# A change to a kernel

A Trainium2 kernel in Tile. Each change is traced through the code before it is run; then its result is given, and at the end why.

## The inputs

From the reference program:

~~~python
D_MODEL = 1024
BATCH = 1
SEQ = 256
DEPTH = 2
CHUNK = 64
EPS = 1e-6
F_MIN = 1e-6
DKA = 128
HA = D_MODEL // DKA
WA = HA * DKA
HB = 8
DKB = D_MODEL // HB
DVB = 2 * DKB
WB_QK = HB * DKB
WB_V = HB * DVB
ROPE_BASE = 10000.0
RET_GN_EPS = 1e-5
NC = 64
HC = D_MODEL // NC
WC = HC * NC
W_LORA = 64
A_LORA = 64
RWKV_GN_EPS = 64e-5
C_SHIFT = 3 * WC + 2 * W_LORA + 2 * A_LORA
IN_SIZES = (WA, WA, WA, WA, WA,
            WB_QK, WB_QK, WB_V, WB_V,
            C_SHIFT, WC,
            3 * D_MODEL)
IN_OFFSETS = tuple(int(v) for v in np.cumsum(IN_SIZES)[:-1])
N_IN = int(sum(IN_SIZES))
kernel_name = "hybrid_hgrn2_retention_rwkv7_bidir"
_first_inputs = setup_inputs
_narrow_inputs = setup_inputs
~~~

The reference program's inputs, by name, type and shape:

~~~text
x: float32 [1, 256, 1024]
norm_g: float32 [2, 1024]
w_in: float32 [2, 1024, 18688]
hgrn_lb_logits: float32 [2, 2, 1024]
hgrn_norm_g: float32 [2, 8, 128]
ret_norm_g: float32 [2, 8, 256]
ret_norm_b: float32 [2, 8, 256]
rwkv_mu: float32 [2, 2, 3328]
rwkv_w0: float32 [2, 2, 1024]
rwkv_w_lora_b: float32 [2, 2, 64, 1024]
rwkv_a0: float32 [2, 2, 1024]
rwkv_a_lora_b: float32 [2, 2, 64, 1024]
rwkv_k_k: float32 [2, 1024]
rwkv_k_a: float32 [2, 1024]
rwkv_r_k: float32 [2, 1024]
rwkv_ln_g: float32 [2, 16, 64]
rwkv_ln_b: float32 [2, 16, 64]
w_branch_a: float32 [2, 1024, 1024]
w_branch_b: float32 [2, 2048, 1024]
w_branch_c: float32 [2, 1024, 1024]
w_out: float32 [2, 1024, 1024]
final_norm_g: float32 [1024]
~~~

## The kernel

This version passes the check below.

~~~python
import math
from contextlib import ExitStack
import concourse.bass as bass
import concourse.tile as tile
from concourse import mybir
from concourse._compat import with_exitstack
F32 = mybir.dt.float32
F32R = mybir.dt.float32r
U32 = mybir.dt.uint32
AF = mybir.ActivationFunctionType
ALU = mybir.AluOpType
AX = mybir.AxisListType
L = 2
D = 1024
T = 256
NIN = 18688
KT = D // 128
NBLK = 93
PB = {"pj": 2, "c": 3, "s": 2, "ab": 1}
KAPPA = math.exp(-0.5)
CLAMP = -80.0
_PCOLS = (("norm_g", 8), ("lb", 32), ("hg", 8), ("rg", 16), ("rb", 16), ("mu", 52), ("w0", 16),
          ("a0", 16), ("kk", 8), ("ka", 8), ("rk", 8), ("lng", 8), ("lnb", 8))
PO = {}
_o = 0
for _n, _c in _PCOLS:
    PO[_n] = _o
    _o += _c
NP = _o
_CCOLS = (("ident", 128), ("bones", 128), ("cent", 128), ("ones", 128), ("masku", 448), ("istack", 64),
          ("r128", 256), ("r64", 512), ("cos", 256), ("sin", 256),
          ("m32", 128), ("m16", 128), ("m8", 128), ("mlt", 128), ("mgt", 128), ("eps", 8))
CO = {}
_o = 0
for _n, _c in _CCOLS:
    CO[_n] = (_o, _o + _c)
    _o += _c
NCST = _o
BK = {}
def _blocks():
    r = [("codes", "w_in", 0, [(11264 + 3072, 256)])]
    for p in range(8):
        r.append((("rk", p), "w_in", 0, [(11264 + 128 * p, 128), (11264 + 1024 + 128 * p, 128)]))
        r.append((("vg", p), "w_in", 0, [(11264 + 2048 + 128 * p, 128), (14592 + 128 * p, 128)]))
    for p in range(4):
        for n, o in (("aff", 1024), ("afb", 2048), ("aq", 0), ("ai", 3072), ("ag", 4096)):
            r.append(((n, p), "w_in", 0, [(o + 256 * p, 256)]))
    for p in range(4):
        r.append((("bq", p), "w_in", 0, [(5120 + 256 * p, 256)]))
        r.append((("bk", p), "w_in", 0, [(6144 + 256 * p, 256)]))
        for h in (2 * p, 2 * p + 1):
            r.append((("bv", h), "w_in", 0, [(7168 + 256 * h, 256)]))
            r.append((("bg", h), "w_in", 0, [(9216 + 256 * h, 256)]))
    for b in range(4):
        c = 256 * b
        for m in range(3):
            r.append((("mg", m, b), "w_in", 0, [(15616 + 1024 * m + c, 256)]))
        r.append((("wa", b), "w_branch_a", 0, [(c, 256)]))
        r.append((("wb0", b), "w_branch_b", 0, [(c, 256)]))
        r.append((("wb1", b), "w_branch_b", 1024, [(c, 256)]))
        r.append((("wc", b), "w_branch_c", 0, [(c, 256)]))
    for b in range(4):
        r.append((("wo", b), "w_out", 0, [(256 * b, 256)]))
    return r
for _i, _b in enumerate(_blocks()):
    BK[_b[0]] = _i
assert len(BK) == NBLK
@with_exitstack
def trunk(ctx: ExitStack, tc, x, wb, pp, lora, cst, gtab, winit, fng, out, parts="ABCT", layers=L, dbg=None):
    nc = tc.nc
    V, S, G, PE = nc.vector, nc.scalar, nc.gpsimd, nc.tensor
    keep = ctx.enter_context(tc.tile_pool(name="keep", bufs=1))
    wp = ctx.enter_context(tc.tile_pool(name="wp", bufs=1))
    ps = ctx.enter_context(tc.tile_pool(name="ps", bufs=1, space=bass.MemoryType.PSUM))
    dr = ctx.enter_context(tc.tile_pool(name="dr", bufs=2, space=bass.MemoryType.DRAM))
    S.preload_act_table_set("natural_log_exp_and_others")
    C = keep.tile([128, NCST], F32, name="cst")
    nc.sync.dma_start(C, cst)
    def cc(n):
        a, b = CO[n]
        return C[:, a:b]
    ident = cc("ident")
    eo = CO["eps"][0]
    EPS = {v: C[:, eo + i:eo + i + 1] for i, v in enumerate((1e-6, 1e-12, 1e-5, 64e-5))}
    P_ = []
    for l in range(L):
        t = keep.tile([128, NP], F32, name=f"pp{l}")
        nc.sync.dma_start(t, pp[l])
        P_.append(t)
    h_hi = keep.tile([128, KT, T], F32R, name="h_hi")
    h_lo = keep.tile([128, KT, T], F32R, name="h_lo")
    DP = []
    for l in range(L):
        d = keep.tile([128, 26 + 8 + 8], F32, name=f"dp{l}")
        p = P_[l]
        mu = p[:, PO["mu"]:PO["mu"] + 52]
        V.tensor_add(d[:, 0:26], mu[:, 0:26], mu[:, 26:52])
        V.tensor_scalar(d[:, 0:26], d[:, 0:26], -1.0, 1.0, op0=ALU.mult, op1=ALU.add)
        V.tensor_scalar(d[:, 26:34], p[:, PO["kk"]:PO["kk"] + 8], -1.0, None, op0=ALU.mult)
        V.tensor_scalar(d[:, 34:42], p[:, PO["ka"]:PO["ka"] + 8], -1.0, 1.0, op0=ALU.mult, op1=ALU.add)
        DP.append(d)
    lb = keep.tile([128, L, 16], F32, name="lb")
    omlb = keep.tile([128, L, 16], F32, name="omlb")
    lgt = P_[0][:, PO["lb"]:PO["lb"] + 32].rearrange("p (l c) -> p l c", l=L)
    mx = keep.tile([128, 16], F32, name="lbmx")
    sm = keep.tile([128, 16], F32, name="lbsm")
    V.tensor_max(mx, lgt[:, 0], lgt[:, 1])
    for l in range(L):
        V.tensor_sub(lb[:, l], lgt[:, l], mx)
    S.activation(lb, lb, AF.Exp)
    V.tensor_add(sm, lb[:, 0], lb[:, 1])
    V.reciprocal(sm, sm)
    for l in range(L):
        V.tensor_mul(lb[:, l], lb[:, l], sm)
    V.tensor_add(lb[:, 1], lb[:, 0], lb[:, 1])
    V.tensor_sub(lb[:, 1], lb[:, 1], lb[:, 0])
    V.tensor_sub(lb[:, 0], lb[:, 0], lb[:, 0])
    V.tensor_scalar(omlb, lb, -1.0, 1.0, op0=ALU.mult, op1=ALU.add)
    def load_w(l, key):
        his, los = [], []
        for h in range(2):
            raw = wp.tile([128, 4, 256], F32, tag="wr", bufs=4, name="wr")
            nc.sync.dma_start(raw, wb[2 * (l * NBLK + BK[key]) + h])
            hi = wp.tile([128, 4, 256], F32R, tag="wh", bufs=3, name="wh")
            S.copy(hi, raw)
            lo = wp.tile([128, 4, 256], F32R, tag="wl", bufs=3, name="wl")
            V.tensor_sub(lo[:, 0:3], raw[:, 0:3], hi[:, 0:3].bitcast(F32))
            G.tensor_sub(lo[:, 3], raw[:, 3], hi[:, 3].bitcast(F32))
            his += [hi[:, k] for k in range(4)]
            los += [lo[:, k] for k in range(4)]
        return his, los
    def feat_mm(o, W, f, h, first=True, last=True):
        (whi, wlo), (hhi, hlo) = W, h
        n = 0
        for k in range(KT):
            for a, b in ((whi, hhi), (whi, hlo), (wlo, hhi)):
                PE.matmul(o, a[k][:, f * 128:(f + 1) * 128], b[:, k, :],
                          start=(first and n == 0), stop=(last and n == 3 * KT - 1))
                n += 1
    def tok_mm(o, W, t, h):
        (whi, wlo), (hhi, hlo) = W, h
        n = 0
        for k in range(KT):
            for a, b in ((hhi, whi), (hlo, whi), (hhi, wlo)):
                PE.matmul(o, a[:, k, t * 128:(t + 1) * 128], b[k], start=(n == 0), stop=(n == 3 * KT - 1))
                n += 1
    def proj(l, key, tok=False):
        W = load_w(l, key)
        o = ps.tile([128, 2, 256], F32, tag="pj", bufs=PB["pj"], name="pj")
        for f in range(2):
            (tok_mm if tok else feat_mm)(o[:, f], W, f, (h_hi, h_lo))
        return o
    def sigmoid_(t, scale=1.0):
        S.activation(t, t, AF.Exp, scale=-scale)
        S.activation(t, t, AF.Ln, bias=1.0)
        S.activation(t, t, AF.Exp, scale=-1.0)
    def rsqrt(o, i, eps, scale=1.0):
        S.activation(o, i, AF.Ln, bias=EPS[eps], scale=scale)
        S.activation(o, o, AF.Exp, scale=-0.5)
    def silu_from(pool, src, shape, tag, tmp, bufs=1, tb=1):
        g = pool.tile(shape, F32, tag=tag, bufs=bufs, name=tag)
        s = pool.tile(shape, F32, tag=tmp, bufs=tb, name=tmp)
        V.tensor_scalar(g, src, CLAMP, None, op0=ALU.max)
        S.activation(s, g, AF.Exp, scale=-1.0)
        S.activation(s, s, AF.Ln, bias=1.0)
        S.activation(s, s, AF.Exp, scale=-1.0)
        G.tensor_mul(g, g, s)
        return g
    def norm_T(l, xs, pool):
        ss = pool.tile([128, 2], F32, tag="n_ss", bufs=1, name="n_ss")
        rs = pool.tile([128, 2], F32, tag="n_rs", bufs=1, name="n_rs")
        xn = pool.tile([128, 2, D], F32, tag="n_xn", bufs=1, name="n_xn")
        for t in range(2):
            S.activation(xn[:, t], xs[:, t], AF.Square, accum_out=ss[:, t:t + 1])
        rsqrt(rs, ss, 1e-6, scale=1.0 / D)
        for t in range(2):
            V.tensor_scalar(xn[:, t], xs[:, t], rs[:, t:t + 1], None, op0=ALU.mult)
        for k2 in range(KT // 2):
            o = ps.tile([128, 2, 256], F32, tag="pj", bufs=PB["pj"], name="pj")
            for j in range(2):
                k = 2 * k2 + j
                for t in range(2):
                    PE.transpose(o[:, j, t * 128:(t + 1) * 128], xn[:, t, k * 128:(k + 1) * 128], ident)
            for j in range(2):
                k = 2 * k2 + j
                g = P_[l][:, PO["norm_g"] + k:PO["norm_g"] + k + 1]
                S.activation(h_hi[:, k], o[:, j], AF.Copy, scale=g)
                V.scalar_tensor_tensor(h_lo[:, k], o[:, j], g, h_hi[:, k].bitcast(F32),
                                       op0=ALU.mult, op1=ALU.subtract)
    pers = {}
    def c_setup(pool):
        def zero(name, shape):
            t = pool.tile(shape, F32, name=name)
            G.memset(t, 0.0)
            pers[name] = t
        for n in ("KI", "abd", "bbd", "kbd", "vtbd"):
            zero(n, [128, 4, 128])
        for n in ("w32", "a21"):
            zero(n, [128, 8, 128])
        for i in range(3):
            zero(f"qp{i}", [128, 2, 128])
        for i in range(2):
            zero(f"st{i}", [128, 128])
        G.tensor_copy(pers["KI"][:, :, 64:128], cc("istack")[:, None, :].to_broadcast([128, 4, 64]))
    cnt = {"qp": 0, "st": 0}
    def rev(ap):
        return ap[:, ::-1]
    def shift(l, src, ft, pool, tag, bufs=1):
        t = pool.tile([128, T], F32, tag=tag, bufs=bufs, name=tag)
        mu = PO["mu"]
        S.activation(t, src, AF.Copy, scale=DP[l][:, ft:ft + 1])
        V.scalar_tensor_tensor(t[:, 1:T], src[:, 0:T - 1], P_[l][:, mu + ft:mu + ft + 1], t[:, 1:T],
                               op0=ALU.mult, op1=ALU.add)
        V.scalar_tensor_tensor(t[:, 0:T - 1], src[:, 1:T], P_[l][:, mu + 26 + ft:mu + 27 + ft], t[:, 0:T - 1],
                               op0=ALU.mult, op1=ALU.add)
        return t
    def c_codes(l, pool):
        o = proj(l, "codes")
        cw = shift(l, o[:, 0], 24, pool, "c_cw")
        ca = shift(l, o[:, 1], 25, pool, "c_ca")
        V.tensor_scalar(cw, cw, -40.0, None, op0=ALU.max)
        sigmoid_(cw, 2.0)
        V.tensor_scalar(cw, cw, 2.0, -1.0, op0=ALU.mult, op1=ALU.add)
        return cw, ca
    def c_prep(l, p, codes, pool):
        st = {}
        pr = P_[l]
        def col(n, i):
            return pr[:, PO[n] + i:PO[n] + i + 1]
        o1 = proj(l, ("rk", p))
        r = shift(l, o1[:, 0], p, pool, "c_r")
        k = shift(l, o1[:, 1], 8 + p, pool, "c_k")
        o2 = proj(l, ("vg", p))
        v = shift(l, o2[:, 0], 16 + p, pool, "c_v")
        st["g"] = silu_from(pool, o2[:, 1], [128, T], "c_g", "c_tmp", bufs=2, tb=3)
        sq = pool.tile([128, T], F32, tag="c_tmp", bufs=3, name="c_sq")
        S.activation(sq, k, AF.Square, scale=col("kk", p))
        pk = ps.tile([128, 2, 256], F32, tag="c", bufs=PB["c"], name="c_pk")
        PE.matmul(pk[:, 0], cc("bones"), sq, start=True, stop=True)
        rsqrt(sq, pk[:, 0], 1e-12)
        nkk = pool.tile([128, T], F32, tag="c_nkk", bufs=1, name="c_nkk")
        V.scalar_tensor_tensor(nkk, k, DP[l][:, 26 + p:27 + p], sq, op0=ALU.mult, op1=ALU.mult)
        lt = pool.tile([128, 4, 128], F32, tag="c_lt", bufs=1, name="c_lt")
        nc.sync.dma_start(lt, lora[l, p])
        xw = pool.tile([128, 4, T], F32, tag="c_xw", bufs=1, name="c_xw")
        for i, n in enumerate(("w0", "a0")):
            o = ps.tile([128, 2, 256], F32, tag="c", bufs=PB["c"], name="c_lo")
            for d in range(2):
                PE.matmul(o[:, d], lt[:, 2 * i + d], codes[i], start=True, stop=True)
            for d in range(2):
                src = rev(o[:, d]) if d else o[:, d]
                V.tensor_scalar(xw[:, 2 * i + d], src, col(n, 8 * d + p), CLAMP, op0=ALU.add, op1=ALU.max)
        sigmoid_(xw)
        ep = pool.tile([128, 2, T], F32, tag="c_ep", bufs=1, name="c_ep")
        V.tensor_tensor_scan(ep.rearrange("p d t -> p (d t)"), cc("r64"), xw[:, 0:2].rearrange("p d t -> p (d t)"),
                             0.0, ALU.mult, ALU.add)
        em = pool.tile([128, 8, 65], F32, tag="c_em", bufs=1, name="c_em")
        G.memset(em[:, :, 0:1], 1.0)
        S.activation(em[:, :, 1:65], ep.rearrange("p d (c t) -> p (d c) t", t=64), AF.Exp, scale=-KAPPA)
        S.activation(ep, ep, AF.Exp, scale=KAPPA)
        a = xw[:, 2:4]
        uu = pool.tile([128, 2, T], F32, tag="c_uu", bufs=1, name="c_uu")
        V.tensor_scalar(uu, a, col("ka", p), DP[l][:, 34 + p:35 + p], op0=ALU.mult, op1=ALU.add)
        us = pool.tile([128, T], F32, tag="c_tmp", bufs=3, name="c_us")
        V.tensor_add(us, uu[:, 0], rev(uu[:, 1]))
        rkk = pool.tile([128, T], F32, tag="c_tmp", bufs=3, name="c_rkk")
        V.scalar_tensor_tensor(rkk, r, col("rk", p), k, op0=ALU.mult, op1=ALU.mult)
        G.tensor_mul(us, us, rkk)
        PE.matmul(pk[:, 1], cc("bones"), us, start=True, stop=True)
        bon = pool.tile([128, T], F32, tag="c_bon", bufs=1, name="c_bon")
        V.tensor_mul(bon, pk[:, 1], v)
        st["bon"] = bon
        KI, abd, bbd, kbd, vtbd = (pers[n] for n in ("KI", "abd", "bbd", "kbd", "vtbd"))
        for d in range(2):
            V.tensor_mul(uu[:, d], uu[:, d], rev(k) if d else k)
        G.tensor_mul(xw[:, 2:4], a, ep)
        Z, vb = [], []
        for d in range(2):
            zf = pool.tile([128, 4 * 576 + 64], F32, tag="c_Z", bufs=4, name="c_Z")
            z = zf[:, 0:2304].rearrange("p (c k) -> p c k", k=576)
            al = zf[:, 64:2368].rearrange("p (c k) -> p c k", k=576)[:, :, 512:576]
            Z.append(z)
            def ch(ap):
                return (rev(ap) if d else ap).rearrange("p (c t) -> p c t", t=64)
            emd = em[:, 4 * d:4 * d + 4]
            V.tensor_mul(KI[:, :, 0:64], uu[:, d].rearrange("p (c t) -> p c t", t=64),
                         ep[:, d].rearrange("p (c t) -> p c t", t=64))
            V.tensor_mul(al, ch(nkk), emd[:, :, 0:64])
            V.tensor_mul(z[:, :, 448:512], ch(r), emd[:, :, 1:65])
            G.tensor_mul(z[:, :, 512:576], cc("istack")[:, None, :].to_broadcast([128, 4, 64]),
                         emd[:, :, 64:65].to_broadcast([128, 4, 64]))
            aed = xw[:, 2 + d].rearrange("p (c t) -> p c t", t=64)
            for h in range(2):
                q = slice(64 * h, 64 * h + 64)
                V.scalar_tensor_tensor(bbd[q, :, q], ch(nkk)[q], -1.0, aed[q], op0=ALU.mult, op1=ALU.mult)
                V.tensor_copy(kbd[q, :, q], KI[q, :, 0:64])
                V.tensor_copy(abd[q, :, q], al[q])
                V.tensor_copy(vtbd[q, :, q], ch(v)[q])
            o = ps.tile([128, 4, 128], F32, tag="c", bufs=PB["c"], name="c_vt")
            for c in range(4):
                PE.transpose(o[:, c], vtbd[:, c], ident)
            t = pool.tile([128, 4, 128], F32, tag="c_vb", bufs=3, name="c_vb")
            S.copy(t, o)
            vb.append(t)
            for c in range(4):
                o = ps.tile([128, 448], F32, tag="c", bufs=PB["c"], name="c_p1")
                PE.matmul(o[:, 0:192], bbd[:, c], zf[:, 576 * c + 448:576 * c + 640], start=True, stop=True)
                PE.matmul(o[:, 192:320], abd[:, c], KI[:, c], start=True, stop=True)
                PE.matmul(o[:, 320:448], kbd[:, c], z[:, c, 448:576], start=True, stop=True)
                V.tensor_mul(z[:, c, 0:448], o, cc("masku"))
        st["Z"], st["vb"] = Z, vb
        return st
    def c_solve(l, p, st, pool):
        Z = st["Z"]
        s1 = dr.tile([4, 8, 32, 32], F32, tag="s1", name="s1")
        for hb in range(4):
            b = hb % 2
            for d in range(2):
                nc.sync.dma_start(s1[hb, 4 * d:4 * d + 4].rearrange("u j i -> j u i"),
                                  Z[d][32 * hb:32 * hb + 32, :, 128 + 32 * b:160 + 32 * b])
        M = pool.tile([128, 32, 32], F32, tag="c_M", bufs=1, name="c_M")
        for q in range(4):
            nc.sync.dma_start(M[32 * q:32 * q + 32], s1.rearrange("h u j i -> (h u) j i"))
        G.memset(M.rearrange("p j i -> p (j i)")[:, 0:1024:33], 1.0)
        W = pool.tile([128, 8, 32], F32, tag="c_W", bufs=1, name="c_W")
        nc.sync.dma_start(W, winit.rearrange("p (c i) -> p c i", i=32))
        for i in range(1, 32):
            n = i // 4 + 1
            tp = pool.tile([128, 8, 32], F32, tag="c_tp", bufs=2, name="c_tp")
            G.tensor_mul(tp[:, 0:n, 0:i + 1], W[:, 0:n, 0:i + 1],
                         M[:, None, 0:i + 1, i].to_broadcast([128, n, i + 1]))
            V.tensor_reduce(W[:, 0:n, i], tp[:, 0:n, 0:i + 1], axis=AX.X, op=ALU.add)
        s2 = dr.tile([32, 8, 4, 32], F32, tag="s2", name="s2")
        for q in range(4):
            nc.sync.dma_start(s2[:, :, q], W[32 * q:32 * q + 32])
        st["s2"] = s2
    def c_scan(l, p, st, pool, ydst):
        Z, vb, s2 = st["Z"], st["vb"], st["s2"]
        s2v = s2.rearrange("(h u) c q i -> h (c q) u i", h=4)
        w, a = pers["w32"], pers["a21"]
        for hb in range(4):
            nc.sync.dma_start(w[32 * hb:32 * hb + 32, :, 32 * hb:32 * hb + 32], s2v[hb])
        for h in range(2):
            for d in range(2):
                G.tensor_scalar(a[64 * h:64 * h + 32, 4 * d:4 * d + 4, 64 * h + 32:64 * h + 64],
                                Z[d][64 * h:64 * h + 32, :, 160:192], 1.0, None, op0=ALU.mult)
        oc = [ps.tile([128, 4, 128], F32, tag="s", bufs=PB["s"], name="c_oc") for d in range(2)]
        sb = [None, None]
        for c in range(4):
            for d in range(2):
                u = 4 * d + c
                o = ps.tile([128, 512], F32, tag="c", bufs=PB["c"], name="c_p2")
                rh = Z[d][:, c, 192:320]
                rb = Z[d][:, c, 0:128]
                PE.matmul(o[:, 0:128], w[:, u], rh, start=True, stop=True)
                y = pool.tile([128, 128], F32, tag="c_y", bufs=2, name="c_y")
                S.copy(y, o[:, 0:128])
                PE.matmul(o[:, 128:256], a[:, u], y, start=True, stop=True)
                t = pool.tile([128, 128], F32, tag="c_t", bufs=2, name="c_t")
                V.tensor_add(t, o[:, 128:256], rh)
                PE.matmul(o[:, 0:128], w[:, u], t, start=True, stop=True)
                qp = pers[f"qp{cnt['qp'] % 3}"]
                cnt["qp"] += 1
                for h in range(2):
                    q = slice(64 * h, 64 * h + 64)
                    i = o[q, 0:128].rearrange("p (a b) -> p a b", a=2)
                    if h:
                        S.copy(qp[q, :, q], i)
                    else:
                        V.tensor_copy(qp[q, :, q], i)
                mm = pool.tile([128, 256], F32, tag="c_mm", bufs=2, name="c_mm")
                PE.matmul(o[:, 256:384], qp[:, 0], rb, start=True, stop=True)
                n = 128
                if c:
                    PE.matmul(o[:, 384:512], qp[:, 1], rb, start=True, stop=True)
                    n = 256
                V.tensor_add(mm[:, 0:n], o[:, 256:256 + n], Z[d][:, c, 320:320 + n])
                PE.matmul(oc[d][:, c], vb[d][:, c], mm[:, 0:128], start=True, stop=(c == 0))
                if c:
                    PE.matmul(oc[d][:, c], sb[d], mm[:, 128:256], start=False, stop=True)
                if c < 3:
                    s_ = pers[f"st{cnt['st'] % 2}"]
                    cnt["st"] += 1
                    for h in range(2):
                        q = slice(64 * h, 64 * h + 64)
                        if h:
                            S.copy(s_[q, q], oc[d][q, c, 64:128])
                        else:
                            V.tensor_copy(s_[q, q], oc[d][q, c, 64:128])
                    o2 = ps.tile([128, 128], F32, tag="c", bufs=PB["c"], name="c_st")
                    PE.transpose(o2, s_, ident)
                    sb[d] = pool.tile([128, 128], F32, tag="c_sb", bufs=2, name="c_sb")
                    S.copy(sb[d], o2)
        osum = pool.tile([128, 4, 64], F32, tag="c_os", bufs=1, name="c_os")
        S.copy(osum, oc[0][:, :, 0:64])
        V.tensor_add(osum, osum, oc[1][:, ::-1, 63::-1])
        of = osum.rearrange("p c t -> p (c t)")
        o = ps.tile([128, 2, 256], F32, tag="c", bufs=PB["c"], name="c_gn")
        PE.matmul(o[:, 0], cc("cent"), of, start=True, stop=True)
        sq = pool.tile([128, T], F32, tag="c_tmp", bufs=3, name="c_sq2")
        S.activation(sq, o[:, 0], AF.Square)
        PE.matmul(o[:, 1], cc("bones"), sq, start=True, stop=True)
        rsqrt(sq, o[:, 1], 64e-5, scale=1.0 / 64)
        V.tensor_mul(of, o[:, 0], sq)
        pr = P_[l]
        V.tensor_scalar(of, of, pr[:, PO["lng"] + p:PO["lng"] + p + 1], pr[:, PO["lnb"] + p:PO["lnb"] + p + 1],
                        op0=ALU.mult, op1=ALU.add)
        V.tensor_add(of, of, st["bon"])
        V.tensor_mul(of, of, st["g"])
        nc.sync.dma_start(ydst[:, p], of)
    def a_pair(l, p, pool, ydst):
        pf = [proj(l, ("aff", p)), None]
        xf = [pool.tile([128, 2, T], F32, tag="s_0", bufs=2, name="a_xf") for _ in range(2)]
        for h in range(2):
            V.tensor_scalar(xf[h][:, 0], pf[0][:, h], CLAMP, None, op0=ALU.max)
        pf[1] = proj(l, ("afb", p))
        for h in range(2):
            V.tensor_scalar(xf[h][:, 1], pf[1][:, h], CLAMP, None, op0=ALU.max)
        pq = proj(l, ("aq", p))
        q = silu_from(pool, pq, [128, 2, T], "s_q", "s_tmp")
        pv = proj(l, ("ai", p), tok=True)
        v = pool.tile([128, 2, T], F32, tag="s_v", bufs=1, name="a_v")
        S.copy(v, pv)
        pg = proj(l, ("ag", p))
        g = silu_from(pool, pg, [128, 2, T], "s_g", "s_tmp")
        for h in range(2):
            a_head(l, 2 * p + h, xf[h], q[:, h], v[:, :, 128 * h:128 * h + 128], g[:, h], pool, ydst)
    def a_head(l, hd, xf, q, v, g, pool, ydst):
        le = pool.tile([128, 2, T], F32, tag="s_1", bufs=2, name="a_le")
        S.activation(le, xf, AF.Exp, scale=-1.0)
        S.activation(le, le, AF.Ln, bias=1.0)
        G.tensor_add(xf, xf, le)
        kq = pool.tile([128, 3, T], F32, tag="a_kq", bufs=1, name="a_kq")
        S.activation(kq[:, 0:3:2], xf, AF.Exp, scale=-1.0)
        S.activation(le, le, AF.Exp, scale=-1.0)
        for d in range(2):
            c = slice(8 * d + hd, 8 * d + hd + 1)
            V.tensor_scalar(kq[:, 2 * d], kq[:, 2 * d], omlb[:, l, c], None, op0=ALU.mult)
            V.tensor_scalar(le[:, d], le[:, d], omlb[:, l, c], lb[:, l, c], op0=ALU.mult, op1=ALU.add)
        V.tensor_scalar(le, le, 1e-6, None, op0=ALU.max)
        S.activation(le, le, AF.Ln)
        S.copy(kq[:, 1], q)
        bb = pool.tile([128, 514], F32, tag="a_bb", bufs=1, name="a_bb")
        V.tensor_tensor_scan(bb[:, 0:256], cc("r128"), le[:, 0], 0.0, ALU.mult, ALU.add)
        V.tensor_tensor_scan(bb[:, 511:255:-1], cc("r128"), rev(le[:, 1]), 0.0, ALU.mult, ALU.subtract)
        b2 = bb[:, 0:512].rearrange("p (d t) -> p d t", d=2)
        br = bb.rearrange("p (d t) -> p d t", d=2)
        pt = pool.tile([128, 4, 128], F32, tag="s_p", bufs=1, name="a_pt")
        def halves(ap, s):
            return ap.rearrange("p d (n h s) -> p d n h s", h=2, s=s)
        def pairs(e, s):
            sl = pool.tile([128, 2, T], F32, tag="a_sl", bufs=2, name="a_sl")
            e5, k5, s5 = halves(e, s), halves(kq, s), halves(sl, s)
            V.tensor_mul(s5[:, :, :, 0], k5[:, 0:2, :, 0], e5[:, :, :, 0])
            G.tensor_mul(s5[:, ::-1, :, 1], k5[:, 1:3, :, 1], e5[:, :, :, 1])
            return sl
        e = pool.tile([128, 2, T], F32, tag="s_e", bufs=2, name="a_e")
        ng = pool.tile([128, 1], F32, tag="a_ng", bufs=2, name="a_ng")
        V.tensor_scalar(ng, b2[:, 1, 128:129], -1.0, None, op0=ALU.mult)
        S.activation(e[:, 0, 128:256], b2[:, 0, 128:256], AF.Exp)
        S.activation(e[:, 1, 0:128], b2[:, 1, 0:128], AF.Exp, scale=-1.0)
        S.activation(e[:, 0, 0:128], b2[:, 0, 0:128], AF.Exp, scale=-1.0, bias=b2[:, 0, 127:128])
        S.activation(e[:, 1, 128:256], b2[:, 1, 128:256], AF.Exp, bias=ng)
        sl = pairs(e, 128)
        o = ps.tile([128, 2, 128], F32, tag="ab", bufs=PB["ab"], name="a_p")
        PE.matmul(o[:, 0], sl[:, 0, 0:128], sl[:, 1, 128:256], start=True, stop=True)
        PE.matmul(o[:, 1], sl[:, 0, 128:256], sl[:, 1, 0:128], start=True, stop=True)
        S.copy(pt[:, 1:3], o)
        diag = pt[:, 0:4:3]
        for s in (64, 32, 16, 8):
            n = 128 // s
            e = pool.tile([128, 2, T], F32, tag="s_e", bufs=2, name="a_e")
            e5, b5 = halves(e, s), halves(b2, s)
            rf = br[:, :, s - 1:256:2 * s][:, :, :, None].to_broadcast([128, 2, n, s])
            V.tensor_sub(e5[:, :, :, 0], rf, b5[:, :, :, 0])
            V.tensor_sub(e5[:, :, :, 1], b5[:, :, :, 1], rf)
            S.activation(e, e, AF.Exp)
            sl = pairs(e, s)
            o = ps.tile([128, 2, 128], F32, tag="ab", bufs=PB["ab"], name="a_p")
            for t in range(2):
                r = slice(128 * t, 128 * t + 128)
                PE.matmul(o[:, t], sl[:, 0, r], sl[:, 1, r], start=True, stop=True)
            if s == 64:
                S.copy(diag, o)
            else:
                V.copy_predicated(diag, mask(f"m{s}"), o)
        e = pool.tile([128, 2, T], F32, tag="s_e", bufs=2, name="a_e")
        rf = br[:, :, 3:256:8][:, :, :, None].to_broadcast([128, 2, 32, 8])
        V.tensor_sub(e.rearrange("p d (n s) -> p d n s", s=8), b2.rearrange("p d (n s) -> p d n s", s=8), rf)
        e2 = pool.tile([128, 2, T], F32, tag="s_e", bufs=2, name="a_e")
        S.activation(e2, e, AF.Exp, scale=-1.0)
        S.activation(e, e, AF.Exp)
        V.tensor_mul(e, e, kq[:, 1:3])
        V.tensor_mul(e2, e2, kq[:, 0:2])
        ks = pool.tile([128, T], F32, tag="a_ks", bufs=1, name="a_ks")
        G.tensor_add(ks, kq[:, 0], kq[:, 2])
        for m, a, b in (("mlt", e2[:, 0], e[:, 0]), ("mgt", e[:, 1], e2[:, 1]), ("ident", ks, kq[:, 1])):
            o = ps.tile([128, 2, 128], F32, tag="ab", bufs=PB["ab"], name="a_p")
            for t in range(2):
                r = slice(128 * t, 128 * t + 128)
                PE.matmul(o[:, t], a[:, r], b[:, r], start=True, stop=True)
            V.copy_predicated(diag, mask(m), o)
        o = ps.tile([128, 2, T], F32, tag="ab", bufs=PB["ab"], name="a_o")
        p4 = pt.rearrange("p (j i) k -> p j (i k)", j=2)
        for t in range(2):
            PE.matmul(o[:, 0], v[:, t], p4[:, t], start=(t == 0), stop=(t == 1))
        y = pool.tile([128, T], F32, tag="a_y", bufs=2, name="a_y")
        rs = pool.tile([128, T], F32, tag="a_rs", bufs=1, name="a_rs")
        S.activation(rs, o[:, 0], AF.Square)
        PE.matmul(o[:, 1], cc("ones"), rs, start=True, stop=True)
        rsqrt(rs, o[:, 1], 1e-6, scale=1.0 / 128)
        c = PO["hg"] + hd
        V.scalar_tensor_tensor(y, o[:, 0], P_[l][:, c:c + 1], rs, op0=ALU.mult, op1=ALU.mult)
        G.tensor_mul(y, y, g)
        nc.sync.dma_start(ydst[:, hd], y)
    def mask(n):
        return cc(n).bitcast(U32)[:, None, :].to_broadcast([128, 2, 128])
    def b_pair(l, p, pool, ydst):
        qk = []
        c4 = cc("cos")[:, None, :].to_broadcast([128, 2, T])
        s4 = cc("sin")[:, None, :].to_broadcast([128, 2, T])
        for n in ("bq", "bk"):
            o = proj(l, (n, p))
            z = pool.tile([128, 2, T], F32, tag="s_0", bufs=2, name="b_z")
            sw = pool.tile([128, 2, T], F32, tag="s_1", bufs=2, name="b_sw")
            S.copy(z, o)
            nc.sync.dma_start(sw[0:64], z[64:128])
            nc.sync.dma_start(sw[64:128], z[0:64])
            G.tensor_mul(sw, sw, s4)
            V.tensor_mul(z, z, c4)
            V.tensor_add(z, z, sw)
            qk.append(z)
        for h in range(2):
            hd = 2 * p + h
            o = proj(l, ("bv", hd), tok=True)
            v = pool.tile([128, 2, T], F32, tag="s_v", bufs=1, name="b_v")
            S.copy(v, o)
            o = proj(l, ("bg", hd))
            g = silu_from(pool, o, [128, 2, T], "s_g", "s_tmp")
            gt = pool.tile([128, 2, T], F32, tag="s_q", bufs=1, name="b_gt")
            nc.sync.dma_start(gt, gtab[hd].rearrange("p (j i) -> p j i", j=2))
            o = ps.tile([128, 2, T], F32, tag="ab", bufs=PB["ab"], name="b_s")
            for t in range(2):
                PE.matmul(o[:, t], qk[1][:, h, 128 * t:128 * t + 128], qk[0][:, h], start=True, stop=True)
            pm = pool.tile([128, 2, T], F32, tag="s_p", bufs=1, name="b_pm")
            V.tensor_mul(pm, o, gt)
            o = ps.tile([128, 2, T], F32, tag="ab", bufs=PB["ab"], name="b_o")
            for t in range(2):
                for j in range(2):
                    PE.matmul(o[:, t], pm[:, j, 128 * t:128 * t + 128], v[:, j], start=(j == 0), stop=(j == 1))
            mv = pool.tile([128, 2, 2], F32, tag="b_mv", bufs=2, name="b_mv")
            rs = pool.tile([128, 2], F32, tag="b_rs", bufs=2, name="b_rs")
            on = pool.tile([128, 2, T], F32, tag="s_e", bufs=2, name="b_on")
            for t in range(2):
                bs = pool.tile([128, 6], F32, tag="b_bs", bufs=2, name="b_bs")
                V.bn_stats(bs, o[:, t])
                V.bn_aggr(mv[:, t], bs)
            rsqrt(rs, mv[:, :, 1], 1e-5)
            for t in range(2):
                V.tensor_scalar(on[:, t], o[:, t], mv[:, t, 0:1], rs[:, t:t + 1], op0=ALU.subtract, op1=ALU.mult)
            o = ps.tile([128, 2, T], F32, tag="ab", bufs=PB["ab"], name="b_t")
            for t in range(2):
                for j in range(2):
                    PE.transpose(o[:, j, 128 * t:128 * t + 128], on[:, t, 128 * j:128 * j + 128], ident)
            y = pool.tile([128, 2, T], F32, tag="s_e", bufs=2, name="b_y")
            for j in range(2):
                c = 2 * hd + j
                V.tensor_scalar(y[:, j], o[:, j], P_[l][:, PO["rg"] + c:PO["rg"] + c + 1],
                                P_[l][:, PO["rb"] + c:PO["rb"] + c + 1], op0=ALU.mult, op1=ALU.add)
            G.tensor_mul(y, y, g)
            nc.sync.dma_start(ydst[:, 2 * hd:2 * hd + 2], y)
    def load_y(src, pool, n):
        raw = pool.tile([128, KT, T], F32, tag="yr", bufs=1, name="yr")
        nc.sync.dma_start(raw, src)
        hi = pool.tile([128, KT, T], F32R, name=f"yh{n}")
        S.copy(hi, raw)
        lo = pool.tile([128, KT, T], F32R, name=f"yl{n}")
        V.tensor_sub(lo, raw, hi.bitcast(F32))
        return hi, lo
    def tail(l, ya, yb, yc, x_src, pool):
        Y = [load_y(ya, pool, 0), load_y(yb[:, 0:8], pool, 1), load_y(yb[:, 8:16], pool, 2), load_y(yc, pool, 3)]
        xs = pool.tile([128, 2, D], F32, name="t_xs")
        nc.sync.dma_start(xs, x_src)
        m_hi = pool.tile([128, KT, T], F32R, name="m_hi")
        m_lo = pool.tile([128, KT, T], F32R, name="m_lo")
        for b in range(4):
            acc = pool.tile([128, 2, T], F32, tag="t_acc", bufs=2, name="t_acc")
            for m in range(3):
                o = proj(l, ("mg", m, b))
                g = pool.tile([128, 2, T], F32, tag="t_g", bufs=2, name="t_g")
                V.tensor_scalar(g, o, CLAMP, None, op0=ALU.max)
                sigmoid_(g)
                o = [ps.tile([128, 256], F32, tag="c", bufs=PB["c"], name="t_o") for f in range(2)]
                br = ((("wa", b), 0),) if m == 0 else ((("wb0", b), 1), (("wb1", b), 2)) if m == 1 else ((("wc", b), 3),)
                for i, (key, y) in enumerate(br):
                    W = load_w(l, key)
                    for f in range(2):
                        feat_mm(o[f], W, f, Y[y], first=(i == 0), last=(i == len(br) - 1))
                for f in range(2):
                    V.tensor_mul((g if m else acc)[:, f], o[f], g[:, f])
                if m:
                    G.tensor_add(acc, acc, g)
            S.copy(m_hi[:, 2 * b:2 * b + 2], acc)
            V.tensor_sub(m_lo[:, 2 * b:2 * b + 2], acc, m_hi[:, 2 * b:2 * b + 2].bitcast(F32))
        for b in range(4):
            W = load_w(l, ("wo", b))
            o = ps.tile([128, 2, 256], F32, tag="pj", bufs=PB["pj"], name="pj")
            for t in range(2):
                tok_mm(o[:, t], W, t, (m_hi, m_lo))
            r = slice(256 * b, 256 * b + 256)
            V.tensor_add(xs[:, :, r], xs[:, :, r], o)
        return xs
    def final_norm(xs, pool):
        gb = pool.tile([128, D], F32, name="f_g")
        nc.sync.dma_start(gb, fng.to_broadcast([128, D]))
        ss = pool.tile([128, 2], F32, name="f_ss")
        rs = pool.tile([128, 2], F32, name="f_rs")
        y = pool.tile([128, 2, D], F32, name="f_y")
        for t in range(2):
            S.activation(y[:, t], xs[:, t], AF.Square, accum_out=ss[:, t:t + 1])
        rsqrt(rs, ss, 1e-6, scale=1.0 / D)
        for t in range(2):
            V.scalar_tensor_tensor(y[:, t], xs[:, t], rs[:, t:t + 1], gb, op0=ALU.mult, op1=ALU.mult)
            nc.sync.dma_start(out[128 * t:128 * t + 128], y[:, t])
    x_src = x.rearrange("(t p) d -> p t d", p=128)
    for l in range(layers):
        with tc.tile_pool(name=f"np{l}", bufs=1) as npool:
            xs = npool.tile([128, 2, D], F32, name="xs")
            nc.sync.dma_start(xs, x_src)
            norm_T(l, xs, npool)
        with tc.tile_pool(name=f"mx{l}", bufs=1) as pool:
            ya, yb, yc = (dbg.get("y" + n) if dbg else dr.tile([128, w, T], F32, tag="y" + n, name="y" + n)
                          for n, w in (("a", 8), ("b", 16), ("c", 8)))
            if "C" in parts:
                c_setup(pool)
                codes = c_codes(l, pool)
            st = {}
            for p in range(-2, 8):
                if "C" in parts:
                    if p >= 0:
                        c_scan(l, p, st.pop(p), pool, yc)
                    if p + 2 < 8:
                        st[p + 2] = c_prep(l, p + 2, codes, pool)
                        c_solve(l, p + 2, st[p + 2], pool)
                if "A" in parts and 0 <= p < 4:
                    a_pair(l, p, pool, ya)
                if "B" in parts and p >= 4:
                    b_pair(l, p - 4, pool, yb)
        if "T" not in parts:
            continue
        with tc.tile_pool(name=f"tl{l}", bufs=1) as pool:
            xs = tail(l, ya, yb, yc, x_src, pool)
            if l + 1 < layers:
                xd = dr.tile([128, 2, D], F32, tag="xd", name="xd")
                nc.sync.dma_start(xd, xs)
                x_src = xd
            elif layers == L:
                final_norm(xs, pool)
            else:
                nc.sync.dma_start(out.rearrange("(t p) d -> p t d", p=128), xs)
def _consts():
    import numpy as np
    c = np.zeros((128, NCST), np.float32)
    def put(n, a):
        c[:, CO[n][0]:CO[n][1]] = a
    i = np.arange(128)
    put("ident", np.eye(128))
    bones = (i[:, None] // 64 == i[None, :] // 64).astype(np.float64)
    put("bones", bones)
    put("cent", np.eye(128) - bones / 64)
    put("ones", np.ones((128, 128)))
    r, j = (i % 64)[:, None], np.arange(64)[None, :]
    one = np.ones((128, 64))
    put("masku", np.concatenate([r <= j, one, r < j, j < r, one, r <= j, one], 1))
    put("istack", r == j)
    t = np.arange(256)
    put("r128", np.broadcast_to(t % 128 != 0, (128, 256)))
    put("r64", np.broadcast_to(np.arange(512) % 64 != 0, (128, 512)))
    inv = 10000.0 ** (-np.arange(0, 128, 2, dtype=np.float32) / np.float32(128))
    ang = (t.astype(np.float32)[:, None] * inv.astype(np.float32)[None, :]).astype(np.float64).T
    put("cos", np.concatenate([np.cos(ang), np.cos(ang)], 0))
    put("sin", np.concatenate([-np.sin(ang), np.sin(ang)], 0))
    jj, ii = i[:, None], i[None, :]
    for s in (32, 16, 8):
        put(f"m{s}", (jj // (2 * s) == ii // (2 * s)) & (jj // s != ii // s))
    put("mlt", (jj // 8 == ii // 8) & (jj < ii))
    put("mgt", (jj // 8 == ii // 8) & (jj > ii))
    for n, v in enumerate((1e-6, 1e-12, 1e-5, 64e-5)):
        c[:, CO["eps"][0] + n] = v
    ln = np.log1p(-np.exp2(-5.0 - np.arange(8, dtype=np.float64)))
    dist = np.abs(np.arange(256)[:, None] - t[None, :])
    g = np.exp(dist[None] * ln[:, None, None]) * 128.0 ** -0.5
    g = g.reshape(8, 2, 128, 256).transpose(0, 2, 1, 3).reshape(8, 128, 512).astype(np.float32)
    ci = np.arange(256)[None, :]
    winit = ((ci % 32) == 4 * (ci // 32) + (i // 32)[:, None]).astype(np.float32)
    return c, np.ascontiguousarray(g), winit
def _pack(inputs):
    import numpy as np
    a = {k: np.asarray(v) for k, v in inputs.items()}
    wb = np.empty((L * NBLK, 2, 128, 4, 256), np.float32)
    for l in range(L):
        for n, (key, mat, r0, cols) in enumerate(_blocks()):
            o = 0
            for c0, w in cols:
                m = a[mat][l, r0:r0 + 1024, c0:c0 + w].reshape(2, 4, 128, w)
                wb[l * NBLK + n, :, :, :, o:o + w] = m.transpose(0, 2, 1, 3)
                o += w
    def tiles(v):
        return v.reshape(-1, 128).T
    pp = np.empty((L, 128, NP), np.float32)
    for l in range(L):
        parts = {
            "norm_g": a["norm_g"][l], "lb": a["hgrn_lb_logits"].reshape(-1), "hg": a["hgrn_norm_g"][l].reshape(-1),
            "rg": a["ret_norm_g"][l].reshape(-1), "rb": a["ret_norm_b"][l].reshape(-1), "mu": a["rwkv_mu"][l].reshape(-1),
            "w0": a["rwkv_w0"][l].reshape(-1), "a0": a["rwkv_a0"][l].reshape(-1), "kk": a["rwkv_k_k"][l],
            "ka": a["rwkv_k_a"][l], "rk": a["rwkv_r_k"][l], "lng": a["rwkv_ln_g"][l].reshape(-1),
            "lnb": a["rwkv_ln_b"][l].reshape(-1),
        }
        for n, c in _PCOLS:
            pp[l, :, PO[n]:PO[n] + c] = tiles(parts[n])
    lora = np.zeros((L, 8, 128, 4, 128), np.float32)
    for i, n in enumerate(("rwkv_w_lora_b", "rwkv_a_lora_b")):
        for d in range(2):
            lora[:, :, 64 * d:64 * d + 64, 2 * i + d] = a[n][:, d].reshape(L, 64, 8, 128).transpose(0, 2, 1, 3)
    c, g, wi = _consts()
    return {"x": a["x"].reshape(T, D), "wb": wb.reshape(-1, 128, 4, 256), "pp": pp, "lora": lora, "cst": c, "gtab": g, "winit": wi,
            "fng": a["final_norm_g"].reshape(1, D)}
def kernel(**inputs):
    import numpy as _np
    import concourse.bacc as _bacc
    import concourse.tile as _tile
    from concourse import mybir as _mybir
    from concourse.bass_utils import run_bass_kernel_spmd as _run
    nc = _bacc.Bacc("TRN2", target_bir_lowering=False, num_devices=1)
    arrays, args = {}, []
    for name, v in _pack(inputs).items():
        v = _np.ascontiguousarray(v)
        arrays[f"in_{name}_dram"] = v
        args.append(nc.dram_tensor(f"in_{name}_dram", v.shape, _mybir.dt.from_np(v.dtype), kind="ExternalInput").ap())
    args.append(nc.dram_tensor("out_0_dram", (T, D), _mybir.dt.float32, kind="ExternalOutput").ap())
    with _tile.TileContext(nc) as tc:
        trunk(tc, *args)
    r = _run(nc, [arrays], core_ids=[0])
    return r.results[0]["out_0_dram"].reshape(1, T, D)
~~~

## The check

Each version is built for the chip and then run in the instruction-level simulator with its race detector on. The run must end, and the outputs must be finite and agree with the reference within bounds. A version can fail by a data race, a semaphore race, a deadlock, NaN or inf, wrong values, a read of memory that it has not written, or a refusal by the build. The simulator fills memory that was never written with NaN and refuses most reads of bytes that still belong to an earlier tile. Tile gives a tile its slot at its first write; tiles of one tag take their slots in the order in which the code first writes them, while other ready work may be reordered; a deadlock over slots is found when the kernel is built.

## Change 1, to the kernel above

~~~diff
--- before.py
+++ after.py
@@ -16,7 +16,7 @@
 NIN = 18688
 KT = D // 128
 NBLK = 93
-PB = {"pj": 2, "c": 3, "s": 2, "ab": 1}
+PB = {"pj": 2, "c": 2, "s": 2, "ab": 2}
 KAPPA = math.exp(-0.5)
 CLAMP = -80.0
 _PCOLS = (("norm_g", 8), ("lb", 32), ("hg", 8), ("rg", 16), ("rb", 16), ("mu", 52), ("w0", 16),
~~~

### Trace

1. The diff has one hunk, the `PB` dictionary. Tag `c` drops from 3 PSUM slots to 2 and tag `ab` rises from 1 to 2. `pj` and `s` stay at 2. No shape, index, operand or other pool changes.

2. Space. Each PSUM tile takes one 2 KiB bank, so the old sum is 2+3+2+1 = 8 and the new sum 2+2+2+2 = 8. The Trainium skill's PSUM page gives 8 banks per partition. The build has room.

3. `ab`, now 2. Users are `a_p`, `a_o`, `b_s`, `b_o` and `b_t`. Each has its own bank, so a matmul with `start=True` into one cannot clear the bits of another. In `a_o` the group on `o[:, 0]` stops at t=1 before `PE.matmul(o[:, 1], cc("ones"), rs...)`, which needs `rs` read from `o[:, 0]`. The `copy_predicated` calls into `diag` share one `pt` tile and stay ordered by its dependencies. One more slot only loosens the waits.

4. `c` in the tail: `o = [ps.tile([128, 256], F32, tag="c", ...) for f in range(2)]`. For m=1 both tiles stay open across `wb0` and `wb1`, which needs exactly 2 slots. They end at `V.tensor_mul((g if m else acc)[:, f], o[f], g[:, f])`, whose `g` was computed earlier. Two are enough here.

5. `c` inside a single `c_scan`. `c_p2` ends with `V.tensor_add(mm[:, 0:n], o[:, 256:256 + n], ...)`. `c_st` is written later, from `oc`, which depends on `mm`. So the scan can run with one `c` slot, and zero slots would stop it.

6. `c` inside `c_prep`. `pk` is first written by the `bones` matmul on `sq` and last read by `V.tensor_mul(bon, pk[:, 1], v)`. Between them come `c_lo` for i=0 and i=1. Slots come from a free pool: `pk` in one, the first `c_lo` in the other, the second `c_lo` in that same one after the two `tensor_scalar` reads. This passes if `pk` can later be released.

7. Question: when can `bon` be written? `bon` has `tag="c_bon", bufs=1`. The loop starts at p=-2: prep(0); p=-1: prep(1); p=0: scan(0), then prep(2). `bon` of prep(0) is last read at the end of scan(0), by `V.tensor_add(of, of, st["bon"])`. So `bon` of prep(1) has no slot until scan(0) is nearly done, and `pk` of prep(1) keeps one `c` slot all that time.

8. Question: does anything else in prep(1) hold a `c` slot until scan(0)? `c_vt` is released by `S.copy(t, o)` into `c_vb`, which has `bufs=3`. Prep(0) fills two (d=0, 1), and prep(1) d=0 fills the third. Prep(1) d=1 needs a fourth, freed only when `PE.matmul(oc[d][:, c], vb[d][:, c], ...)` of scan(0) has run for d=0, c=3. Its `c_vt` therefore also keeps a `c` slot.

9. The count before the change: 3 slots, `pk`(1) in one, `c_vt`(1, d=1) in one, one left. The four `c_p1` of d=1 pass through it one by one. Then scan(0) does the same with `c_p2`/`c_st`, as in step 5. After d=0, c=3 the `c_vb` slot frees and `c_vt` goes; `c_gn` runs, then `bon`(0) is read and `pk`(1) goes. This closes.

10. The count after: 2 slots. `pk`(1) takes one. `c_lo`, `c_vt`(d=0) and the four `c_p1`(d=0) pass through the other. Then `c_vt`(1, d=1) takes it and cannot leave. The next first write of tag `c` is `c_p1` of d=1, c=0, which finds no slot. Scan(0)'s `c_p2` comes after it in the tag's order, so it waits too.

11. The cycle: scan(0) waits for a `c` slot; the slots wait for `bon` and the fourth `c_vb`; both of those wait for scan(0). Reordering of other ready work does not help, because first writes within a tag keep code order. A and B parts take no `c` slots and free none of these tags. Tags `c_Z` (4) and `c_g` (2) hold two generations and add nothing.

12. Weighing: the cycle arises in layer 0 at prep(1), on every schedule, while slots are allocated at build. No race or wrong value can come first, since nothing runs. The forecast is a deadlock over PSUM slots of tag `c`, found at the build.

Verdict before the run: it deadlocks (chance of passing: 4 in 100).

### Result

The version deadlocked.

~~~text
DeadlockException: Deadlock detected!
Tile c_v_1344 (needed by I-1345, InstActivation from kernel.py::211) is waiting for a slot of tag 'c_v' (without tag= or offset=, a tile's tag is its name) of pool 'mx0' (bufs=1); all of that tag's slots are held by c_v_776.
Tile c_bon_825 (needed by I-826, InstTensorTensor from kernel.py::271) is waiting for a slot of tag 'c_bon' (without tag= or offset=, a tile's tag is its name) of pool 'mx0' (bufs=1); all of that tag's slots are held by c_bon_442.
Tile c_lt_2486 (needed by I-2487, InstDMACopy from kernel.py::244) is waiting for a slot of tag 'c_lt' (without tag= or offset=, a tile's tag is its name) of pool 'mx0' (bufs=1); all of that tag's slots are held by c_lt_1363.
Tile c_em_2504 (needed by I-2505, InstMemset from kernel.py::258) is waiting for a slot of tag 'c_em' (without tag= or offset=, a tile's tag is its name) of pool 'mx0' (bufs=1); all of that tag's slots are held by c_em_1381.
Tile c_vb_888 (needed by I-889, InstTensorCopy from kernel.py::303) is waiting for a slot of tag 'c_vb' (without tag= or offset=, a tile's tag is its name) of pool 'mx0' (bufs=3); all of that tag's slots are held by c_vb_465, c_vb_505, c_vb_848.
Tile c_p1_890 (needed by I-891, InstMatmult from kernel.py::307) is waiting for a slot of tag 'c' of pool 'ps' (bufs=2); all of that tag's slots are held by c_pk_789, c_vt_883.
Tile c_W_1493 (needed by I-1494, InstDMACopy from kernel.py::326) is waiting for a slot of tag 'c_W' (without tag= or offset=, a tile's tag is its name) of pool 'mx0' (bufs=1); all of that tag's slots are held by c_W_925.
Tile pj_2418 (needed by I-2419, InstMatmult from kernel.py::137) is waiting for a slot of tag 'pj' (without tag= or offset=, a tile's tag is its name) of pool 'ps' (bufs=2); all of that tag's slots are held by pj_1295, pj_2347.
[cut]
~~~

## Trying a fix

Steps 7 to 11 found it. The message matches: `c_p1_890` finds both `c` slots held by `c_pk_789`, waiting on `c_bon_825`, and `c_vt_883`, waiting on `c_vb_888`. One holder must go; a second `c_bon` slot frees `pk`, with `c_os` paying its 1 KiB.

~~~diff
--- before.py
+++ after.py
@@ -268,5 +268,5 @@
         G.tensor_mul(us, us, rkk)
         PE.matmul(pk[:, 1], cc("bones"), us, start=True, stop=True)
-        bon = pool.tile([128, T], F32, tag="c_bon", bufs=1, name="c_bon")
+        bon = pool.tile([128, T], F32, tag="c_bon", bufs=2, name="c_bon")
         V.tensor_mul(bon, pk[:, 1], v)
         st["bon"] = bon
@@ -392,5 +392,5 @@
                     sb[d] = pool.tile([128, 128], F32, tag="c_sb", bufs=2, name="c_sb")
                     S.copy(sb[d], o2)
-        osum = pool.tile([128, 4, 64], F32, tag="c_os", bufs=1, name="c_os")
+        osum = pool.tile([128, 4, 64], F32, tag="c_tmp", bufs=3, name="c_os")
         S.copy(osum, oc[0][:, :, 0:64])
         V.tensor_add(osum, osum, oc[1][:, ::-1, 63::-1])
~~~

`pk`(1) leaves once `bon`(1) is written, so only `c_vt`(1, d=1) keeps a `c` slot; the other passes `c_p1`, then scan(0) through d=0, c=3, which frees `c_vb`. SBUF stays level: `c_bon` gains 1 KiB, `c_os` gives up 1 KiB. The new risk is `osum` in `c_tmp`: it precedes prep(2)'s tiles in tag order, and prep(1)'s can all leave without scan(0). A hidden second cycle is possible but unlikely. Chance of passing: 88 in 100.

The patched version passed the check.

The run confirms that a second `c_bon` slot breaks the cycle with `"c": 2` and `"ab": 2` kept; the patched version was not run on a chip. The patch cures the fault. `osum` gives up its own slot and now shares `c_tmp`'s three. That hunk was not tested alone, so its need is not proven. `c_vb` still has three slots, and a fourth would free the other holder.

## Why change 1 failed

The rule, stated in the check, is that first writes within a tag keep code order: a later pair's tile that cannot leave holds its slot against the earlier pair's scan. Before the change the third `c` slot stayed free of such holders. Two slots suffice only when at most one holder waits on that scan; the `c_bon` and `c_vb` counts had made it two.

On a chip. The build stops while the instructions are being ordered, so no program exists and nothing reaches a chip.

The trace in hindsight. Step 10 decided it, with the two backward waits of steps 7 and 8; the run agrees, since freeing the first of them was enough. The sums of step 2 (8 and 8) and the three-slot account of step 9 recount correctly. Step 3's claim that a second `ab` slot does no harm fits the patched version, which keeps `"ab": 2`.

To carry over. When a tag loses a slot in software-pipelined code, count the tiles of the later stage that come first in the tag's order and whose release waits on single- or few-buffered outputs still held for the earlier stage. Keep beyond them the slots that the earlier stage needs at once to finish, here one, or give enough of those outputs another buffer.
